# A change to a kernel

A Trainium2 kernel in raw Bass. Each change is traced through the code before it is run; then its result is given, and at the end why.

## The inputs

From the reference program:

~~~python
D_MODEL = 1024
BATCH = 1
SEQ = 512
DEPTH = 2
HEAD_DIM = 64
ROPE_THETA = 500000.0
NORM_EPS = 1e-6
Q_BLOCK = 128
A_HEADS = 4
A_Q_DIM = A_HEADS * 2 * HEAD_DIM
A_K_DIM = A_HEADS * 2 * HEAD_DIM
A_V_DIM = A_HEADS * 2 * HEAD_DIM
B_HEADS = 8
B_Q_DIM = B_HEADS * HEAD_DIM
B_KV_DIM = HEAD_DIM
IDX_HEADS = 4
IDX_DIM = 32
IDX_Q_DIM = IDX_HEADS * IDX_DIM
IDX_TOPK_MAX = 256
C_HEADS = 8
C_DIM = C_HEADS * HEAD_DIM
MOBA_BLOCK = 256
MOBA_TOPK = 3
MOBA_Q_CHUNK = 64
N_BRANCH = 3
BRANCH_WIDTH = 512
GATE_DIM = N_BRANCH * D_MODEL
IN_SPLIT = (A_Q_DIM, A_K_DIM, A_V_DIM,
            B_Q_DIM, B_KV_DIM, B_KV_DIM, IDX_Q_DIM, IDX_DIM, IDX_HEADS,
            C_DIM, C_DIM, C_DIM,
            GATE_DIM)
D_IN = (A_Q_DIM + A_K_DIM + A_V_DIM + B_Q_DIM + 2 * B_KV_DIM + IDX_Q_DIM + IDX_DIM
        + IDX_HEADS + 3 * C_DIM + GATE_DIM)
D_FF = -(-8 * D_MODEL // (3 * 256)) * 256
kernel_name = "hybrid_diff_dsa_moba_gated_block"
_drawn_inputs = setup_inputs
def setup_inputs(seed: int = 0) -> dict:
    key = jax.random.key(seed)
    ks = jax.random.split(key, 14)
    f32 = jnp.float32
    x = jax.random.normal(ks[0], (BATCH, SEQ, D_MODEL), f32)
    offset = jax.random.randint(ks[1], (BATCH, 1), 0, 1024, dtype=jnp.int32)
    positions = (offset + jnp.arange(SEQ, dtype=jnp.int32)[None, :]).astype(jnp.int32)
    w_in = jax.random.normal(ks[2], (DEPTH, D_MODEL, D_IN), f32) * D_MODEL ** -0.5
    w_branch = jax.random.normal(ks[3], (DEPTH, N_BRANCH, BRANCH_WIDTH, D_MODEL), f32) * BRANCH_WIDTH ** -0.5
    w_out = jax.random.normal(ks[4], (DEPTH, D_MODEL, D_MODEL), f32) * D_MODEL ** -0.5
    lambda_q1 = jax.random.normal(ks[5], (DEPTH, HEAD_DIM), f32) * 0.1
    lambda_k1 = jax.random.normal(ks[6], (DEPTH, HEAD_DIM), f32) * 0.1
    lambda_q2 = jax.random.normal(ks[7], (DEPTH, HEAD_DIM), f32) * 0.1
    lambda_k2 = jax.random.normal(ks[8], (DEPTH, HEAD_DIM), f32) * 0.1
    subln_g = 1.0 + 0.02 * jax.random.normal(ks[9], (DEPTH, 2 * HEAD_DIM), f32)
    norm_g = 1.0 + 0.02 * jax.random.normal(ks[10], (DEPTH, 4, D_MODEL), f32)
    w_ffn_in = jax.random.normal(ks[11], (DEPTH, D_MODEL, 2 * D_FF), f32) * D_MODEL ** -0.5
    w_ffn_out = jax.random.normal(ks[12], (DEPTH, D_FF, D_MODEL), f32) * D_FF ** -0.5
    return {"x": x, "positions": positions, "w_in": w_in, "w_branch": w_branch,
            "w_out": w_out, "lambda_q1": lambda_q1, "lambda_k1": lambda_k1,
            "lambda_q2": lambda_q2, "lambda_k2": lambda_k2, "subln_g": subln_g,
            "norm_g": norm_g, "w_ffn_in": w_ffn_in, "w_ffn_out": w_ffn_out}
def setup_inputs(seed=0):
    import zlib
    import numpy as np
    out = dict(_drawn_inputs(seed))
    spreads = {}
    factors = {}
    for name, (base, spread) in spreads.items():
        noise = np.random.default_rng([zlib.crc32(name.encode()), seed]).standard_normal(out[name].shape)
        drawn = base * np.exp(spread * noise) if base else spread * noise
        out[name] = __import__('jax').numpy.asarray(drawn.astype(out[name].dtype))
    for name, factor in factors.items():
        out[name] = (out[name] * factor).astype(out[name].dtype)
    return out
~~~

## The kernel

This version passes the check below. Parts that the changes do not touch are left out, as marked.

~~~python
import math
from contextlib import ExitStack
import numpy as np
import concourse.bass as bass
from concourse import mybir
from concourse.alu_op_type import AluOpType as ALU
P = 128
DEPTH, SEQ, D = 2, 512, 1024
KD = D // P
NT = SEQ // P
HD = 64
NPAIR = 4
WIDTH = 512
KW = WIDTH // P
FF = 2816
KF = FF // P
TOPK = min(256, SEQ // 4)
EPS = 1e-6
SCALE = HD ** -0.5
GCOLS = 2048
ARENA_KIB = 95
BIG = 1e30
TAKEN = -3e38
G_MISC = 0
G_QKV = (3, 13, 21)
G_GATE = (9, 17, 29)
G_BRANCH = (15, 27, 33)
G_OUT = 35
G_FIN = 39
G_FOUT = 61
NG = 72
T_MISC = 0
T_QKV = (4, 16, 28)
T_BRANCH = (20, 40, 48)
T_ATTENTION = (16, 28, 48)
T_FIN = 56
NTILE = 100
RING = 4
GATE_BANK = 3
NSUM = KD - 1
STAT_BANK = (4, 0)
SRING = 3
TILES_OF = dict([(0, 2), (1, 1), (2, 1)]
                + [(g, 2) for b, n in enumerate((6, 2, 6)) for g in range(G_QKV[b], G_QKV[b] + n)]
                + [(g, 4) for b in range(3) for g in (G_BRANCH[b], G_BRANCH[b] + 1)]
                + [(g, 2) for g in range(G_FIN, G_FOUT)])
TILE_DONE, NACC = [], 0
for _g in sorted(TILES_OF):
    for _i in range(TILES_OF[_g]):
        if _i == TILES_OF[_g] - 1:
            TILE_DONE.append(("group", _g))
        else:
            NACC += 1
            TILE_DONE.append(("tile", NACC))
ACC_FIN = TILE_DONE[T_FIN][1]
assert len(TILE_DONE) == NTILE
Y_DONE = ([("tile", m // 2 + 1) if m % 2 == 0 else ("group", G_OUT + m // 2) for m in range(KD)],
          [("tile", KD // 2 + m + 1) if m < KD - 1 else ("group", NG - 1) for m in range(KD)])
NY = KD // 2 + KD - 1
X0 = 16
ROPE_AT = (11, 15, 23)
NROPE = 23
NIDX = 3
UNITS = NPAIR * NT
NU = 3 * UNITS
MAPS = 2 * UNITS
NM = 3 * MAPS
ROUNDS = TOPK // 8
WMASK = [0, 2 * P, 5 * P, 9 * P]
NBC = 2 * UNITS
ITERATIONS = UNITS + 2
GATE_SPANS = (2, 2, 2, 2, 2, 2, 3, 3)
GATE_STEPS = [m * KD + KD * n // span for m, span in enumerate(GATE_SPANS) for n in range(span)] + [KD * KD]
assert len(GATE_STEPS) == ITERATIONS + 1
C_INV, C_SGN64, C_SGN32, NCONST = 0, 1, 2, 3
def lam_init(layer):
    return 0.8 - 0.6 * math.exp(-0.3 * layer)
def two_pi_parts():
    left, parts = 2 * math.pi, []
    for _ in range(3):
        step = 2.0 ** (math.floor(math.log2(left)) - 7)
        parts.append(math.floor(left / step) * step)
        left -= parts[-1]
    return parts + [left]
def trunk(nc, x_in, pos_in, w_in, lam_in, subg_in, g_in, const_in, out):
    f32, f32r, bf16, i32 = mybir.dt.float32, mybir.dt.float32r, mybir.dt.bfloat16, mybir.dt.int32
    ACT = mybir.ActivationFunctionType
    X = mybir.AxisListType.X
    ctx = ExitStack()
    with ctx:
        def sb(name, shape, dt=f32):
            return ctx.enter_context(nc.sbuf_tensor(name, shape, dt))
        def sem(name):
            return ctx.enter_context(nc.semaphore(name))
        x = sb("x", [P, KD, SEQ])
        hhi = sb("hhi", [P, KD, SEQ], f32r)
        hlo = sb("hlo", [P, KD, SEQ], f32r)
        raw = [sb(f"raw{s}", [P, GCOLS]) for s in range(2)]
        whi = [sb(f"whi{s}", [P, GCOLS], f32r) for s in range(2)]
        wlo = [sb(f"wlo{s}", [P, GCOLS], f32r) for s in range(2)]
        cos64, sin64, cos32, sin32 = (sb(n, [P, SEQ]) for n in ("cos64", "sin64", "cos32", "sin32"))
        tmp = [sb(f"tmp{i}", [P, SEQ]) for i in range(3)]
        ident = sb("ident", [P, P])
        identb = sb("identb", [P, P], bf16)
        causal = sb("causal", [P, P])
        causalb = sb("causalb", [P, P], bf16)
        ones = sb("ones", [P, P])
        const = sb("const", [P, NCONST])
        eps = sb("eps", [P, 1])
        half_pi = sb("half_pi", [P, 1])
        g_all = sb("g_all", [P, DEPTH, 4 * KD])
        g_cur = sb("g_cur", [P, 4 * KD])
        subg_all = sb("subg_all", [P, DEPTH, P])
        subg = sb("subg", [P, P])
        lam_s = sb("lam_s", [P, DEPTH, 2])
        neglam_all = sb("neglam_all", [P, DEPTH])
        neglam = sb("neglam", [P, 1])
        negmax = sb("negmax", [P, UNITS, 2])
        esum = sb("esum", [P, UNITS, 2])
        rinv = sb("rinv", [P, UNITS, 2])
        ratio = sb("ratio", [P, 1])
        dev = sb("dev", [P, NT])
        inv = sb("inv", [P, NT])
        ysq = sb("ysq", [P, UNITS])
        ystd = sb("ystd", [P, UNITS])
        yrs = sb("yrs", [P, UNITS])
        top8 = sb("top8", [P, 8])
        kb = sb("kb", [P, SEQ])
        sumsq = kb
        y0 = sb("y0", [P, SEQ])
        unused = sb("unused", [P, P])
        arena_at = -(-nc.sbuf_base // 32) * 32
        sb("arena", [P, ARENA_KIB * 256])
        assert nc.sbuf_base == arena_at + ARENA_KIB * 1024
        def at(name, kib, shape, dt=f32):
            return nc.alloc_sbuf_tensor_at(name, shape, dt, offset=arena_at + kib * 1024)
        lam_v = at("lam_v", 0, [P, DEPTH * 4, HD])
        q = at("q", 0, [P, NPAIR, SEQ])
        k = at("k", 8, [P, NPAIR, SEQ])
        v = at("v", 16, [P, NT, WIDTH])
        iq = at("iq", 24, [P, SEQ])
        ik = at("ik", 26, [P, SEQ])
        bvw = at("bvw", 28, [P, NT, P])
        maskb = at("maskb", 30, [P, WMASK[-1]], bf16)
        scores = at("scores", 33, [P, WMASK[-1]])
        ytok = at("ytok", 38, [P, UNITS, P])
        prob = [at(f"prob{i}", 46 + 4 * i, [P, 2, SEQ]) for i in range(2)]
        pt = [at(f"pt{i}", 54 + 4 * i, [P, 2, NT, P]) for i in range(2)]
        yhi = at("yhi", 46, [P, KW, SEQ], f32r)
        ylo = at("ylo", 54, [P, KW, SEQ], f32r)
        gate = at("gate", 62, [P, KD, SEQ])
        merged = at("merged", 78, [P, KD, SEQ])
        mhi = at("mhi", 0, [P, KD, SEQ], f32r)
        mlo = at("mlo", 16, [P, KD, SEQ], f32r)
        rs_res = at("rs_res", 88, [P, SEQ])
        res = [at(f"res{i}", 90 + 2 * i, [P, SEQ]) for i in range(2)]
        ahi = at("ahi", 0, [P, KF, SEQ], f32r)
        alo = at("alo", 44, [P, KF, SEQ], f32r)
        ps = ctx.enter_context(nc.psum_tensor("ps", [P, 8, SEQ], f32))
        lam_loaded, angle_loaded, small_loaded, stored = sem("lam_loaded"), sem("angle_loaded"), sem("small_loaded"), sem("stored")
        consts_made, lam_dots_ready, prelude_exp = sem("consts_made"), sem("lam_dots_ready"), sem("prelude_exp")
        angle_ready, sin_done = sem("angle_ready"), sem("sin_done")
        raw_full = [sem(f"raw_full{s}") for s in range(2)]
        whi_ready = [sem(f"whi_ready{s}") for s in range(2)]
        w_ready = [sem(f"w_ready{s}") for s in range(2)]
        group_done = [sem(f"group_done{s}") for s in range(2)]
        acc_ready = sem("acc_ready")
        acc_free = [sem(f"acc_free{b}") for b in range(RING)]
        sq_ready, sum_ready, stat_ready, std_ready = sem("sq_ready"), sem("sum_ready"), sem("stat_ready"), sem("std_ready")
        inv_ready, rs_ready = sem("inv_ready"), sem("rs_ready")
        pre_ready, hhi_ready, h_ready, x_ready = sem("pre_ready"), sem("hhi_ready"), sem("h_ready"), sem("x_ready")
        y_ready, y0_copied = sem("y_ready"), sem("y0_copied")
        rope_ready = sem("rope_ready")
        idx_ready, idx_used, mask_ready = sem("idx_ready"), sem("idx_used"), sem("mask_ready")
        s_ready, max_ready, exp_ready, diff_ready = sem("s_ready"), sem("max_ready"), sem("exp_ready"), sem("diff_ready")
        t_ready, pt0_ready, pt1_ready = sem("t_ready"), sem("pt0_ready"), sem("pt1_ready")
        o_ready, ytok_ready, ysq_ready, ystd_ready = sem("o_ready"), sem("ytok_ready"), sem("ysq_ready"), sem("ystd_ready")
        ynorm_ready, yt_ready, yhi_ready, y_split = sem("ynorm_ready"), sem("yt_ready"), sem("yhi_ready"), sem("y_split")
        m_split = sem("m_split")
        act_split = sem("act_split")
        gate_ready, gate_free, sig_ready = sem("gate_ready"), sem("gate_free"), sem("sig_ready")
        def add_squares(eng, l, n, c):
            eng.wait_ge(sq_ready, l * 4 * KD + n * KD + c + 1)
            eng.tensor_tensor(sumsq[:], sumsq[:] if c > 1 else tmp[0][:], tmp[c % 3][:], ALU.add).then_inc(sum_ready, 1)
        def units():
            for u in range(UNITS):
                yield u, u // NT, u % NT, (u % NT + 1) * P
        block = ctx.enter_context(nc.Block())
        @block.sync
        def _(sp):
            sp.dma_start(lam_v[:].rearrange("p l n -> p (l n)"), lam_in.to_broadcast([P, DEPTH * 4 * HD])).then_inc(lam_loaded, 16)
            sp.dma_start(const[:], const_in).then_inc(angle_loaded, 16)
            sp.dma_start(y0[:].bitcast(i32), pos_in.to_broadcast([P, SEQ])).then_inc(angle_loaded, 16)
            sp.dma_start(x[:], x_in).then_inc(x_ready, X0)
            sp.dma_start(raw[0][:], w_in[0]).then_inc(raw_full[0], 16)
            sp.dma_start(g_all[:], g_in).then_inc(small_loaded, 16)
            sp.dma_start(subg_all[:].rearrange("p l n -> p (l n)"), subg_in.to_broadcast([P, DEPTH * P])).then_inc(small_loaded, 16)
            sp.dma_start(raw[1][:], w_in[1]).then_inc(raw_full[1], 16)
            with sp.Fori(1, DEPTH * NG // 2) as j:
                for s in range(2):
                    sp.wait_ge(w_ready[s], j)
                    sp.dma_start(raw[s][:], w_in[bass.ds(j * 2 + s, 1), :, :].rearrange("g p n -> (g p) n")).then_inc(raw_full[s], 16)
            for c in range(KD):
                sp.wait_ge(x_ready, X0 + DEPTH * 2 * KD - KD + c + 1)
                sp.dma_start(out[:, c, :], x[:, c, :]).then_inc(stored, 16)
            sp.wait_ge(stored, 16 * KD)
        @block.gpsimd
        def _(pool):
            for t in (ident, identb, causal, causalb):
                pool.memset(t[:], 0.0).then_inc(consts_made, 1)
            pool.memset(ones[:], 1.0).then_inc(consts_made, 1)
            pool.memset(eps[:], EPS).then_inc(consts_made, 1)
            pool.memset(half_pi[:], math.pi / 2).then_inc(consts_made, 1)
            pool.wait_ge(consts_made, 7)
            for t in (ident, identb):
                pool.affine_select(out=t[:], in_=t[:], compare_op=ALU.not_equal, fill=1.0, base=0,
                                   pattern=[[-1, P]], channel_multiplier=1).then_inc(consts_made, 1)
            for t in (causal, causalb):
                pool.affine_select(out=t[:], in_=t[:], compare_op=ALU.is_ge, fill=-BIG, base=0,
                                   pattern=[[-1, P]], channel_multiplier=1).then_inc(consts_made, 1)
            def low_weights(l, n, s):
                pool.wait_ge(whi_ready[s], l * (NG // 2) + n + 1)
                pool.tensor_tensor(wlo[s][:], raw[s][:], whi[s][:].bitcast(f32), ALU.subtract).then_inc(w_ready[s], 1)
            def sum_squares(l, n):
                for c in range(1, KD):
                    pool.drain()
                    add_squares(pool, l, n, c)
            with pool.Fori(0, DEPTH) as l:
                sum_squares(l, 0)
                low_weights(l, 0, 0)
                low_weights(l, 0, 1)
                with pool.Fori(1, G_FIN // 2 + 1) as n:
                    for s in range(2):
                        low_weights(l, n, s)
                sum_squares(l, 2)
                with pool.Fori(G_FIN // 2 + 1, NG // 2) as n:
                    for s in range(2):
                        low_weights(l, n, s)
        @block.tensor
        def _(pe):
            pe.wait_ge(consts_made, 11)
            def group_wait(l, g):
                pe.wait_ge(w_ready[g % 2], l * (NG // 2) + g // 2 + 1)
            def bank_wait(l, t):
                if t >= RING:
                    pe.wait_ge(acc_free[t % RING], l * (NTILE // RING) + t // RING)
            def product(dst, terms, rhs, first=True, final=True):
                rhi, rlo = rhs
                n = len(terms)
                for i, (wh, wl, c) in enumerate(terms):
                    pe.matmul(dst, wh, rhi(c), start=(first and i == 0), stop=False)
                    pe.matmul(dst, wh, rlo(c), start=False, stop=False)
                    last = pe.matmul(dst, wl, rhi(c), start=False, stop=(final and i == n - 1))
                return last
            def cols(s, kk, width, c0, n):
                o = kk * width + c0
                return whi[s][:, o:o + n], wlo[s][:, o:o + n]
            h = (lambda c: hhi[:, c, :], lambda c: hlo[:, c, :])
            y = (lambda c: yhi[:, c, :], lambda c: ylo[:, c, :])
            m_ = (lambda c: mhi[:, c, :], lambda c: mlo[:, c, :])
            def two_tiles_as_ready(s, banks, chunk_ready, before, rhs, first_done):
                rhi, rlo = rhs
                for c in range(KD):
                    pe.wait_ge(chunk_ready, before + (c + 1))
                    for a, bank in enumerate(banks):
                        wh, wl = cols(s, c, 256, a * P, P)
                        pe.matmul(ps[:, bank, :], wh, rhi(c), start=(c == 0), stop=False, skip_group_check=True)
                        pe.matmul(ps[:, bank, :], wh, rlo(c), start=False, stop=False, skip_group_check=True)
                        last = pe.matmul(ps[:, bank, :], wl, rhi(c), start=False, stop=(c == KD - 1), skip_group_check=True)
                        if c == KD - 1:
                            last.then_inc(group_done[s] if a else first_done, 1)
            def feature_tiles(l, g, t, n=2, nk=KD, width=256, rhs=h, before_tile=None):
                group_wait(l, g)
                for i in range(n):
                    if before_tile:
                        before_tile(i)
                    bank_wait(l, t + i)
                    last = product(ps[:, (t + i) % RING, :],
                                   [(*cols(g % 2, kk, width, i * P, P), kk) for kk in range(nk)], rhs)
                    last.then_inc(group_done[g % 2] if i == n - 1 else acc_ready, 1)
            def token_tiles(l, g, t, ntile, per, width):
                group_wait(l, g)
                s = g % 2
                for i in range(ntile):
                    bank_wait(l, t + i)
                    for j in range(per):
                        tt = i * per + j
                        dst = ps[:, (t + i) % RING, j * width:(j + 1) * width]
                        for kk in range(KD):
                            hh, hl = (a[:, kk, tt * P:(tt + 1) * P] for a in (hhi, hlo))
                            wh, wl = (a[s][:, kk * 256:kk * 256 + width] for a in (whi, wlo))
                            pe.matmul(dst, hh, wh, start=(kk == 0), stop=False)
                            pe.matmul(dst, hh, wl, start=False, stop=False)
                            last = pe.matmul(dst, hl, wh, start=False, stop=(kk == KD - 1))
                    last.then_inc(group_done[s] if i == ntile - 1 else acc_ready, 1)
            def statistic(l, n):
                bank = STAT_BANK[n % 2]
                if n % 2:
                    pe.wait_ge(y0_copied, l * 2 + n // 2 + 1)
                pe.wait_ge(sum_ready, l * 4 * NSUM + (n + 1) * NSUM)
                for j in range(NT):
                    mm = pe.matmul(ps[:, bank, j:j + 1], sumsq[:, j * P:(j + 1) * P], ones[:, 0:1], start=True, stop=True)
                mm.then_inc(stat_ready, 1)
                pe.wait_ge(inv_ready, l * 4 + n + 1)
                for j in range(NT):
                    mm = pe.matmul(ps[:, bank, j * P:(j + 1) * P], inv[:, j:j + 1].to_broadcast([P, P]), ident[:],
                                   start=True, stop=True)
                mm.then_inc(rs_ready, 1)
            def indexer(l, i):
                pe.wait_ge(rope_ready, l * NROPE + NIDX)
                if i > 1:
                    pe.wait_ge(idx_used, l * (NT - 1) + i - 1)
                for hh in range(4):
                    r = slice(32 * hh, 32 * hh + 32)
                    mm = pe.matmul(ps[:, 4 + hh, 0:(i + 1) * P], iq[r, i * P:(i + 1) * P], ik[r, 0:(i + 1) * P],
                                   start=True, stop=True)
                mm.then_inc(idx_ready, 1)
            def logits(l, b, u, p, i, w):
                if b == 1 and i >= 1 and u < NT:
                    pe.wait_ge(mask_ready, l * (NT - 1) + i)
                for c in range(2):
# ... lines 322 to 327 left out
                    pe.matmul(ps[:, bank, 0:w], q[r, p, i * P:(i + 1) * P], kt, start=True, stop=False)
                    if b == 1 and i >= 1:
                        mm = pe.matmul(ps[:, bank, 0:w], identb[:], maskb[:, WMASK[i - 1]:WMASK[i]], start=False, stop=True)
                    else:
                        mm = pe.matmul(ps[:, bank, i * P:w], identb[:], causalb[:], start=False, stop=True)
                    mm.then_inc(s_ready, 1)
            def gate_steps(l, b, n):
                for step in range(GATE_STEPS[n], GATE_STEPS[n + 1]):
                    m, kk = step // KD, step % KD
                    g = G_GATE[b] + m // 2
                    if kk == 0 and m % 2 == 0:
                        group_wait(l, g)
                    if kk == 0 and m:
                        pe.wait_ge(gate_free, l * 3 * KD + (b * KD + m))
                    last = product(ps[:, GATE_BANK, :], [(*cols(g % 2, kk, 256, (m % 2) * P, P), kk)], h,
                                   first=kk == 0, final=kk == KD - 1)
                    if kk == KD - 1:
                        last.then_inc(group_done[g % 2] if m % 2 else gate_ready, 1)
            def pt_bank(b, u, c):
                return 4 + (u % 2 if b == 0 else c)
# ... lines 348 to 389 left out
            def to_features(l, b, pairs):
                for p in pairs:
                    if b == 0:
                        pe.wait_ge(ynorm_ready, l * NPAIR + p + 1)
                    else:
                        pe.wait_ge(ytok_ready, l * NU + b * UNITS + (p + 1) * NT)
                    if p >= 2:
                        pe.wait_ge(y_split, l * 3 * NPAIR + b * NPAIR + p - 1)
                    for i in range(NT):
                        mm = pe.transpose(ps[:, 4 + p % 2, i * P:(i + 1) * P], ytok[:, p * NT + i, :], ident[:])
                    mm.then_inc(yt_ready, 1)
            def branch_product(l, b):
                pe.wait_ge(y_split, l * 3 * NPAIR + (b + 1) * NPAIR)
                for half in range(2):
                    feature_tiles(l, G_BRANCH[b] + half, T_BRANCH[b] + 4 * half, n=4, nk=KW, width=512, rhs=y)
# ... lines 405 to 416 left out
                    feature_tiles(l, g + 3, t + 6)
                    token_tiles(l, g + 4, t + 8, 2, 2, 256)
                    token_tiles(l, g + 5, t + 10, 2, 2, 256)
            with pe.Fori(0, DEPTH) as l:
                statistic(l, 0)
                group_wait(l, G_MISC)
                two_tiles_as_ready(G_MISC % 2, (T_MISC, T_MISC + 1), h_ready, l * 2 * KD, h, acc_ready)
                feature_tiles(l, G_MISC + 1, T_MISC + 2, n=1)
                token_tiles(l, G_MISC + 2, T_MISC + 3, 1, NT, P)
                projections(l, 0)
                for b in range(3):
                    attention(l, b)
                    pe.wait_ge(gate_free, l * 3 * KD + (b + 1) * KD)
                    if b < 2:
                        projections(l, b + 1)
                    else:
                        to_features(l, b, range(NPAIR))
                    branch_product(l, b)
                for bank in range(RING):
                    pe.wait_ge(acc_free[bank], l * (NTILE // RING) + T_FIN // RING)
                for g in range(4):
                    group_wait(l, G_OUT + g)
                    s = (G_OUT + g) % 2
                    if g == 0:
                        two_tiles_as_ready(s, (0, 1), m_split, l * KD, m_, y_ready)
                        continue
                    for i in range(2):
                        last = product(ps[:, 2 * g + i, :], [(*cols(s, kk, 256, i * P, P), kk) for kk in range(KD)], m_)
                        last.then_inc(group_done[s] if i else y_ready, 1)
                statistic(l, 1)
                statistic(l, 2)
                with pe.Fori(0, KF // 2) as j:
                    for i in range(2):
                        g = G_FIN + i
                        s = g % 2
                        pe.wait_ge(w_ready[s], l * (NG // 2) + j + (g // 2 + 1))
                        for a in range(2):
                            pe.wait_ge(acc_free[2 * i + a], l * (NTILE // RING) + j + T_FIN // RING)
                        two_tiles_as_ready(s, (2 * i, 2 * i + 1), h_ready, l * 2 * KD + KD, h, acc_ready)
                def ffn_out(s, rhs, first, final):
                    order = [*range(RING, KD), *range(RING)] if first else range(KD)
                    for m in order:
                        if first and m < RING:
                            pe.wait_ge(acc_free[m], l * (NTILE // RING) + NTILE // RING)
                        for kk in range(2):
                            wh, wl = cols(s, kk, D, m * P, P)
                            ah, al = rhs(kk)
                            pe.matmul(ps[:, m, :], wh, ah, start=(first and kk == 0), stop=False, skip_group_check=True)
                            pe.matmul(ps[:, m, :], wh, al, start=False, stop=False, skip_group_check=True)
                            last = pe.matmul(ps[:, m, :], wl, ah, start=False, stop=(final and kk == 1), skip_group_check=True)
                        if m == order[-1]:
                            last.then_inc(group_done[s], 1)
                        elif final:
                            last.then_inc(y_ready, 1)
                def act_static(k0):
                    return lambda kk: (ahi[:, k0 + kk, :], alo[:, k0 + kk, :])
                group_wait(l, G_FOUT)
                pe.wait_ge(act_split, l * KF + 2)
                ffn_out(G_FOUT % 2, act_static(0), True, False)
                with pe.Fori(0, 4) as j:
                    for i in range(2):
                        g = G_FOUT + 1 + i
                        if i == 0:
                            pe.wait_ge(act_split, l * KF + KF)
                        pe.wait_ge(w_ready[g % 2], l * (NG // 2) + j + (g // 2 + 1))
                        ffn_out(g % 2, lambda kk: tuple(a[:, bass.ds(j * 4 + (2 + 2 * i + kk), 1), :].rearrange("p a n -> p (a n)")
                                                        for a in (ahi, alo)), False, False)
                for i in range(2):
                    g = G_FOUT + 9 + i
                    group_wait(l, g)
                    ffn_out(g % 2, act_static(KF - 4 + 2 * i), False, i == 1)
                statistic(l, 3)
        @block.scalar
        def _(act):
            act.wait_ge(consts_made, 11)
            act.wait_ge(lam_dots_ready, 1)
            act.activation(lam_s[:], lam_s[:], ACT.Exp).then_inc(prelude_exp, 1)
            for i, (signed_angle, cos, sin) in enumerate(((res[0], cos64, sin64), (res[1], cos32, sin32))):
                act.wait_ge(angle_ready, 2 * i + 1)
                act.activation(sin[:], signed_angle[:], ACT.Sin).then_inc(sin_done, 1)
                act.wait_ge(angle_ready, 2 * i + 2)
                act.activation(cos[:], cos[:], ACT.Sin, scale=-1.0, bias=half_pi[:]).then_inc(sin_done, 1)
            def square(l, n, c, src):
                if c >= 3:
                    act.wait_ge(sum_ready, l * 4 * NSUM + n * NSUM + c - 2)
                act.activation(tmp[c % 3][:], src, ACT.Square).then_inc(sq_ready, 1)
            def load_sqrt():
                act.activation(unused[:, 0:1], eps[:], ACT.Sqrt)
            def deviation(l, n):
                act.wait_ge(stat_ready, l * 4 + n + 1)
                act.activation(dev[:], ps[:, STAT_BANK[n % 2], 0:NT], ACT.Sqrt, scale=1.0 / D, bias=eps[:]).then_inc(std_ready, 1)
            def pre_norm(l, n):
                for c in range(KD):
                    act.wait_ge(x_ready, l * 2 * KD + (X0 + (c + 1 if n else c + 1 - KD)))
                    square(l, n, c, x[:, c, :])
                deviation(l, n)
                round_weights(l, G_FIN + 1 if n else G_MISC + 1)
                for c in range(KD):
                    act.wait_ge(pre_ready, l * 2 * KD + (n // 2) * KD + c + 1)
                    act.activation(hhi[:, c, :], tmp[1 + c % 2][:], ACT.Copy).then_inc(hhi_ready, 1)
            def result_norm(l, n):
                act.drain()
                load_sqrt()
                for m in range(KD):
                    if n == 1 and m % 2 == 0 and m:
                        round_weights(l, G_OUT + m // 2 + 1)
                    how, count = Y_DONE[n // 2][m]
                    if how == "group":
                        act.wait_ge(group_done[count % 2], l * (NG // 2) + count // 2 + 1)
                    else:
                        act.wait_ge(y_ready, l * NY + count)
                    square(l, n, m, ps[:, m, :])
                deviation(l, n)
            def tile_wait(l, t):
                how, count = TILE_DONE[t]
                if how == "group":
                    act.wait_ge(group_done[count % 2], l * (NG // 2) + count // 2 + 1)
                else:
                    act.wait_ge(acc_ready, l * NACC + count)
            def round_weights(l, g):
                s, n = g % 2, g // 2
                act.wait_ge(raw_full[s], (l * (NG // 2) + (n + 1)) * 16)
                if n:
                    act.wait_ge(group_done[s], l * (NG // 2) + n)
                act.activation(whi[s][:], raw[s][:], ACT.Copy).then_inc(whi_ready[s], 1)
            def exponentials(l, b, u, p, i, w):
                n = l * NU + b * UNITS + u
                for c in range(2):
                    act.wait_ge(max_ready, l * NM + (b * MAPS + 2 * u + c + 1))
                    if u >= 2:
                        act.wait_ge(t_ready, n - 1)
                    act.activation(prob[u % 2][:, c, 0:w], ps[:, (2 * u + c) % SRING, 0:w], ACT.Exp,
                                   bias=negmax[:, u, c:c + 1], accum_out=esum[:, u, c:c + 1]).then_inc(exp_ready, 1)
            def keep_gate(l, b, m):
                g = G_GATE[b] + m // 2
                if m % 2:
                    act.wait_ge(group_done[g % 2], l * (NG // 2) + g // 2 + 1)
                else:
                    act.wait_ge(gate_ready, l * 3 * KD // 2 + (b * KD // 2 + m // 2 + 1))
                act.activation(gate[:, m, :], ps[:, GATE_BANK, :], ACT.Copy).then_inc(gate_free, 1)
            def copy_transposed(l, b, u, p, i, w):
                n = l * NU + b * UNITS + u
                act.wait_ge(t_ready, n + 1)
                if u >= 2:
                    act.wait_ge(o_ready, n - 1)
                bank = 4 + (u % 2 if b == 0 else 0)
                act.activation(pt[u % 2][:, 0, 0:i + 1, :], ps[:, bank, 0:w].rearrange("p (k q) -> p k q", q=P),
                               ACT.Copy).then_inc(pt0_ready, 1)
            def values(l, b):
                g, t = G_QKV[b], T_QKV[b]
                round_weights(l, g + 4)
                round_weights(l, g + 5)
                for n in range(4):
                    tile_wait(l, t + 8 + n)
                    vg, hf = n // 2, n % 2
                    act.activation(v[:, 2 * hf:2 * hf + 2, vg * 256:(vg + 1) * 256],
                                   ps[:, (t + n) % RING, :].rearrange("p (t n) -> p t n", t=2), ACT.Copy)\
                       .then_inc(acc_free[(t + n) % RING], 1)
                    if hf:
                        round_weights(l, g + 6 + vg)
            def high_results(l, b, pairs):
                for p in pairs:
                    act.wait_ge(yt_ready, l * 3 * NPAIR + b * NPAIR + p + 1)
                    act.activation(yhi[:, p, :], ps[:, 4 + p % 2, :], ACT.Copy).then_inc(yhi_ready, 1)
            with act.Fori(0, DEPTH) as l:
                act.drain()
                load_sqrt()
                round_weights(l, G_MISC)
                pre_norm(l, 0)
                round_weights(l, 2)
                round_weights(l, 3)
                tile_wait(l, T_MISC + 3)
                act.activation(bvw[:].rearrange("p t n -> p (t n)"), ps[:, (T_MISC + 3) % RING, :], ACT.Copy)\
                   .then_inc(acc_free[(T_MISC + 3) % RING], 1)
                round_weights(l, 4)
                round_weights(l, G_QKV[0] + 2)
                round_weights(l, G_QKV[0] + 3)
                values(l, 0)
                for b in range(3):
                    g = G_GATE[b] + 6
                    every = list(units())
                    for n in range(UNITS + 3):
                        if n < UNITS:
                            exponentials(l, b, *every[n])
                        for m in range(KD):
                            if n < ITERATIONS and GATE_STEPS[n] <= m * KD + KD - 1 < GATE_STEPS[n + 1]:
                                keep_gate(l, b, m)
                        if 0 <= n - 1 < UNITS:
                            copy_transposed(l, b, *every[n - 1])
                        for m in range(1, KD, 2):
                            if n < ITERATIONS and GATE_STEPS[n] <= m * KD + KD - 1 < GATE_STEPS[n + 1]:
                                round_weights(l, G_GATE[b] + m // 2 + 2)
                        if b == 0 and n >= 3:
                            u = n - 3
                            if u:
                                act.wait_ge(ysq_ready, l * UNITS + u)
                            act.wait_ge(ytok_ready, l * NU + u + 1)
                            act.activation(unused[:], ytok[:, u, :], ACT.Square, accum_out=ysq[:, u:u + 1]).then_inc(ysq_ready, 1)
                    if b == 0:
                        act.wait_ge(ysq_ready, l * UNITS + UNITS)
                        act.activation(ystd[:], ysq[:], ACT.Sqrt, scale=1.0 / (2 * HD), bias=eps[:]).then_inc(ystd_ready, 1)
                    high_results(l, b, (0, 1))
                    if b < 2:
                        round_weights(l, g)
                    high_results(l, b, (2, 3))
                    act.wait_ge(gate_free, l * 3 * KD + (b + 1) * KD)
                    for m in range(KD):
                        act.activation(gate[:, m, :], gate[:, m, :], ACT.Sigmoid).then_inc(sig_ready, 1)
                    if b < 2:
                        round_weights(l, g + 1)
                    if b == 1:
                        values(l, 2)
                    round_weights(l, G_BRANCH[b] + 2)
                    round_weights(l, G_BRANCH[b] + 3)
                result_norm(l, 1)
                pre_norm(l, 2)
                with act.Fori(0, KF // 2) as j:
                    for i in range(2):
                        act.wait_ge(acc_ready, l * NACC + j * 2 + (ACC_FIN + i))
                        act.wait_ge(acc_free[2 * i + 1], l * (NTILE // RING) + j + T_FIN // RING)
                        act.activation(tmp[i][:], ps[:, 2 * i, :], ACT.Silu)\
                           .then_inc(acc_free[2 * i], 1)
                        s, n = (G_FIN + i) % 2, (G_FIN + i + 2) // 2
                        act.wait_ge(raw_full[s], (l * (NG // 2) + j + (n + 1)) * 16)
                        act.wait_ge(group_done[s], l * (NG // 2) + j + n)
                        act.activation(whi[s][:], raw[s][:], ACT.Copy).then_inc(whi_ready[s], 1)
                for g in range(G_FOUT + 2, NG):
                    round_weights(l, g)
                result_norm(l, 3)
        @block.vector
        def _(dve):
            parts = two_pi_parts()
            dve.wait_ge(lam_loaded, 16)
            lam4 = lam_v[:].rearrange("p (l v) d -> p l v d", v=4)
            lam_q, lam_k = lam4[:, :, 0:2, :], lam4[:, :, 2:4, :]
            lam_p = tmp[0][:, 0:DEPTH * 2 * HD].rearrange("p (l v d) -> p l v d", l=DEPTH, v=2)
            dve.tensor_tensor(lam_p, lam_q, lam_k, ALU.mult)
            dve.drain()
            dve.tensor_reduce(lam_s[:], lam_p, axis=X, op=ALU.add).then_inc(lam_dots_ready, 1)
            dve.wait_ge(angle_loaded, 16 * 2)
            angle, turns = res
            dve.tensor_copy(turns[:], y0[:].bitcast(i32))
            dve.drain()
            dve.tensor_scalar(angle[:], turns[:], const[:, C_INV:C_INV + 1], None, ALU.mult)
            dve.drain()
            magic = 1.5 * 2 ** 23
            dve.tensor_scalar(turns[:], angle[:], 1 / (2 * math.pi), magic, ALU.mult, ALU.add)
            dve.drain()
            dve.tensor_scalar(turns[:], turns[:], magic, None, ALU.subtract)
            dve.drain()
            for part in parts:
                dve.scalar_tensor_tensor(angle[:], turns[:], -part, angle[:], ALU.mult, ALU.add)
                dve.drain()
            dve.tensor_scalar(angle[:], angle[:], -3.1415925, 3.1415925, ALU.max, ALU.min)
            dve.drain()
            dve.stream_shuffle(turns[:], angle[:], [*range(16, 24), *range(8, 16), *range(8), *range(24, 32)])
            for a, cos, sgn in ((angle, cos64, C_SGN64), (turns, cos32, C_SGN32)):
                dve.drain()
                dve.tensor_scalar(a[:], a[:], const[:, sgn:sgn + 1], None, ALU.mult).then_inc(angle_ready, 1)
                dve.drain()
                dve.scalar_tensor_tensor(cos[:], a[:], -1.0, a[:], ALU.mult, ALU.max).then_inc(angle_ready, 1)
            dve.wait_ge(small_loaded, 16 * 2)
            dve.wait_ge(prelude_exp, 1)
# ... lines 680 to 686 left out
            def tile_wait(l, t):
                dve.drain()
                how, count = TILE_DONE[t]
                if how == "group":
                    dve.wait_ge(group_done[count % 2], l * (NG // 2) + count // 2 + 1)
                else:
                    dve.wait_ge(acc_ready, l * NACC + count)
            def rotate(l, t, dst, cos, sin, mask, scale=1.0):
                src = ps[:, t % RING, :]
                tile_wait(l, t)
                dve.scalar_tensor_tensor(tmp[2][:], src, scale, cos[:], ALU.mult, ALU.mult)
                dve.stream_shuffle(tmp[1][:], src, mask).then_inc(acc_free[t % RING], 1)
                dve.drain()
                dve.scalar_tensor_tensor(tmp[1][:], tmp[1][:], scale, sin[:], ALU.mult, ALU.mult)
                dve.drain()
                dve.tensor_tensor(dst, tmp[1][:], tmp[2][:], ALU.add).then_inc(rope_ready, 1)
            def inverse_deviation(l, n):
                dve.drain()
                dve.wait_ge(std_ready, l * 4 + n + 1)
                dve.reciprocal(inv[:], dev[:]).then_inc(inv_ready, 1)
            def pre_norm(l, n):
                inverse_deviation(l, n)
                dve.wait_ge(rs_ready, l * 4 + n + 1)
                rs = ps[:, STAT_BANK[0], :]
                at_ = l * 2 * KD + (n // 2) * KD
                for c in range(KD + 1):
                    if c < KD:
                        if c >= 2:
                            dve.wait_ge(hhi_ready, at_ + c - 1)
                            dve.wait_ge(h_ready, at_ + c - 1)
                        dve.scalar_tensor_tensor(tmp[1 + c % 2][:], x[:, c, :], g_cur[:, n * KD + c:n * KD + c + 1], rs,
                                                 ALU.mult, ALU.mult).then_inc(pre_ready, 1)
                    if c >= 1:
                        dve.wait_ge(hhi_ready, at_ + c)
                        dve.wait_ge(pre_ready, at_ + c)
                        dve.tensor_tensor(hlo[:, c - 1, :], tmp[1 + (c - 1) % 2][:], hhi[:, c - 1, :].bitcast(f32),
                                          ALU.subtract).then_inc(h_ready, 1)
            def result_norm(l, n):
# ... lines 725 to 734 left out
                for c in range(KD):
                    if c >= 2:
                        dve.wait_ge(x_ready, l * 2 * KD + (X0 + (n // 2) * KD + c - 1))
                    src = y0[:] if c == 0 else ps[:, c, :]
                    dve.scalar_tensor_tensor(res[c % 2][:], src, g_cur[:, n * KD + c:n * KD + c + 1], rs_res[:],
                                             ALU.mult, ALU.mult)
                    dve.drain()
                    dve.tensor_tensor(x[:, c, :], x[:, c, :], res[c % 2][:], ALU.add).then_inc(x_ready, 1)
            def index_scores(l, i):
                w = (i + 1) * P
# ... lines 745 to 760 left out
            def top_k_rounds(first, n):
                for r in range(first, first + n):
                    i = 1 + r // ROUNDS
                    score = scores[:, WMASK[i - 1]:WMASK[i]]
                    dve.drain()
                    dve.max(out=top8[:], in_=score)
                    dve.drain()
                    dve.match_replace(out=score, in_to_replace=top8[:], in_values=score, imm_value=TAKEN)
                    if r % ROUNDS == ROUNDS - 1:
                        dve.drain()
                        dve.tensor_scalar(maskb[:, WMASK[i - 1]:WMASK[i]], score, TAKEN / 2, -BIG, ALU.is_gt, ALU.mult)\
                           .then_inc(mask_ready, 1)
            def maxima(l, b, u, p, i, w):
                for c in range(2):
                    dve.drain()
                    m = 2 * u + c
                    dve.wait_ge(s_ready, l * NM + (b * MAPS + m + 1))
                    dve.tensor_reduce(negmax[:, u, c:c + 1], ps[:, m % SRING, 0:w], axis=X, op=ALU.max, negate=True)\
                       .then_inc(max_ready, 1)
            def after_exp(l, b, u, p, i, w):
                dve.drain()
                dve.wait_ge(exp_ready, l * NM + (b * MAPS + 2 * u + 2))
                dve.reciprocal(rinv[:, u, :], esum[:, u, :])
                if b == 0:
                    pr = prob[u % 2]
                    dve.drain()
                    dve.scalar_tensor_tensor(ratio[:], esum[:, u, 0:1], rinv[:, u, 1:2], neglam[:], ALU.mult, ALU.mult)
                    dve.drain()
                    dve.scalar_tensor_tensor(pr[:, 0, 0:w], pr[:, 1, 0:w], ratio[:], pr[:, 0, 0:w],
                                             ALU.mult, ALU.add).then_inc(diff_ready, 1)
            def copy_transposed(l, b, u, p, i, w):
                n = l * NU + b * UNITS + u
                dve.wait_ge(t_ready, n + 1)
                if u >= 2:
                    dve.wait_ge(o_ready, n - 1)
                dve.tensor_copy(pt[u % 2][:, 1, 0:i + 1, :], ps[:, 5, 0:w].rearrange("p (k q) -> p k q", q=P)).then_inc(pt1_ready, 1)
            def results(l, b, u, p, i, w):
                dve.wait_ge(o_ready, l * NU + b * UNITS + u + 1)
                o = ps[:, 6 + u % 2, :]
                if b == 0:
                    op = dve.tensor_scalar(ytok[:, u, :], o[:, 0:P], rinv[:, u, 0:1], None, ALU.mult)
                else:
                    for c in range(2):
                        op = dve.tensor_scalar(ytok[:, u, c * HD:(c + 1) * HD], o[:, c * HD:(c + 1) * HD],
                                               rinv[:, u, c:c + 1], None, ALU.mult)
                op.then_inc(ytok_ready, 1)
            def low_results(l, b, pairs):
                for p in pairs:
                    dve.wait_ge(yhi_ready, l * 3 * NPAIR + b * NPAIR + p + 1)
                    dve.tensor_tensor(ylo[:, p, :], ps[:, 4 + p % 2, :], yhi[:, p, :].bitcast(f32), ALU.subtract).then_inc(y_split, 1)
            def projections(l, b):
                for i in range(4):
                    rotate(l, T_QKV[b] + i, q[:, i, :], cos64, sin64, swap[64], SCALE)
                    if b and i in (1, 2):
                        low_results(l, b - 1, (2 * i - 2, 2 * i - 1))
                    if b == 0 and i in (1, 3):
                        index_scores(l, (i + 1) // 2)
                if b != 1:
                    for i in range(4):
                        rotate(l, T_QKV[b] + 4 + i, k[:, i, :], cos64, sin64, swap[64])
                        if b == 0 and i == 1:
                            index_scores(l, 3)
            with dve.Fori(0, DEPTH) as l:
# ... lines 824 to 834 left out
                for b in range(3):
                    every = list(units())
                    for n in range(ITERATIONS):
                        if 1 <= n <= UNITS:
                            after_exp(l, b, *every[n - 1])
                        if n < UNITS:
                            maxima(l, b, *every[n])
                        if b == 0 and n < 14:
                            top_k_rounds(20 + 2 * n, 2)
                        if b and 0 <= n - 1 < UNITS:
                            copy_transposed(l, b, *every[n - 1])
                        if n >= 2:
# ... lines 847 to 889 left out
def groups(a, width):
    kk = GCOLS // width
    kdim, n = a.shape
    a = a.reshape(kdim // (P * kk), kk, P, n // width, width)
    return a.transpose(3, 0, 2, 1, 4).reshape(-1, P, GCOLS)
# ... lines 895 to 914 left out
def constants():
    c = np.zeros((P, NCONST), np.float32)
    for n, sgn, first in ((64, C_SGN64, 0), (32, C_SGN32, 16)):
        rot = n // 4
        freq = np.power(np.float32(500000.0), -np.arange(rot // 2, dtype=np.float32) * np.float32(2.0) / np.float32(rot))
        for p in range(P):
            if first <= p % 32 < first + rot:
                c[p, C_INV] = freq[(p % 32 - first) % (rot // 2)]
            if p % n < rot:
                c[p, sgn] = -1.0 if p % n < rot // 2 else 1.0
    return c
def kernel(x, positions, w_in, w_branch, w_out, lambda_q1, lambda_k1, lambda_q2, lambda_k2, subln_g, norm_g,
# ... lines 927 to 931 left out
    arrays = {
        "x_in": np.ascontiguousarray(x[0].T.reshape(KD, P, SEQ).transpose(1, 0, 2)),
        "pos_in": np.ascontiguousarray(np.asarray(positions)),
        "w_in": weight_stream(w_in, w_branch, w_out, w_ffn_in, w_ffn_out),
# ... lines 936 to 942 left out
    args = [nc.dram_tensor(n, a.shape, mybir.dt.from_np(a.dtype), kind="ExternalInput").ap() for n, a in arrays.items()]
    out = nc.dram_tensor("out", (P, KD, SEQ), mybir.dt.float32, kind="ExternalOutput").ap()
# ... lines 945 to 949 left out
~~~

## The check

Each version is built for the chip and then run in the instruction-level simulator with its race detector on. The run must end, and the outputs must be finite and agree with the reference within bounds. A version can fail by a data race, a semaphore race, a deadlock, NaN or inf, wrong values, a read of memory that it has not written, or a refusal by the build. The simulator fills memory that was never written with NaN and refuses most reads of bytes that still belong to an earlier tile.

## Change 1, to the kernel above

~~~diff
--- before.py
+++ after.py
@@ -509,6 +509,8 @@
                 for c in range(KD):
                     act.wait_ge(x_ready, l * 2 * KD + (X0 + (c + 1 if n else c + 1 - KD)))
                     square(l, n, c, x[:, c, :])
+                    if n == 0 and c == 2:
+                        round_weights(l, G_MISC)
                 deviation(l, n)
                 round_weights(l, G_FIN + 1 if n else G_MISC + 1)
                 for c in range(KD):
@@ -581,7 +583,6 @@
             with act.Fori(0, DEPTH) as l:
                 act.drain()
                 load_sqrt()
-                round_weights(l, G_MISC)
                 pre_norm(l, 0)
                 round_weights(l, 2)
                 round_weights(l, 3)
~~~

### Trace

1. Hunk one adds, inside the scalar engine's `pre_norm`, `if n == 0 and c == 2: round_weights(l, G_MISC)`. It reads `raw[0]`, writes `whi[0]`, waits on `raw_full[0]` and increments `whi_ready[0]`. Hunk two deletes the same call ahead of `pre_norm(l, 0)`. No allocation, bank or shape changes.

2. Does the call still run exactly once per layer? `n` and `c` are Python integers, and `pre_norm` is called with n = 0 and n = 2. Only n = 0, c = 2 matches, so there is one emission in the body. `round_weights` is defined before the Fori traces it, and `pre_norm` already called it for `G_MISC + 1`. The operands are the old ones.

3. Is the order of `whi_ready[0]` kept? Slot 0 sees group 0 during the squares, then group 2 after `pre_norm`; slot 1 sees group 1 after `deviation`. The pool's `low_weights(l, 0, 0)` waits for `l * 36 + 1`, which is 1 in layer 0 and 37 in layer 1. Each count still names the same activation.

4. Can the new place close a cycle? The scalar queue is now square 0, 1, 2, round group 0, square 3. Square 3 waits for `sum_ready` at `l*28 + 1`, which the pool gives after squares 0 and 1. The pool does all of `sum_squares(l, 0)` before `low_weights(l, 0, 0)` and needs squares only. The round waits for `raw_full[0]` at 16 in layer 0, from an unconditional load. In layer 1 it waits for 37*16 = 592. That load is at j = 36 and waits for `w_ready[0]` at 36, group 70 of layer 0, which the pool finishes before its second `sum_squares(l, 0)`. PE's `statistic(l, 0)` sits after these and feeds none of them. No cycle forms.

5. With g // 2 = 0, `round_weights` skips `group_done`. In layer 1, is PE finished with `whi[0]` of group 70? The preceding `result_norm(0, 3)` ends its squares on `Y_DONE[1][7]`, group 71, waiting for `group_done[1]` at 36. Those matmuls follow group 70's, and matmuls complete in program order. The pool's reads of `whi[0]` for group 70 are covered by `w_ready[0]` at 36, through the 592 wait. The new place is later than the old one, so both still precede the write.

6. Squares 0 to 2 now run without the earlier `raw_full[0]` wait. Are the `tmp` buffers free? In layer 0, `tmp[0]` was the lambda product; its reduction gives `lam_dots_ready`, awaited at the top of the scalar program. In layer 1, the last sums of `result_norm(0, 3)` are covered: `deviation` waited for `stat_ready`, which PE gives after waiting for all seven sums. `sumsq` was read by those same matmuls.

7. Is `x` there? In layer 1, square 0 waits for 16 + 16 + 1 - 8 = 25, chunk 0's final add in layer 0 (16 + 8 + 1); square 2 waits for 27, chunk 2. In layer 0 the thresholds are 9, 10, 11, up to 16 for c = 7, against one DMA with `.then_inc(x_ready, X0)`, X0 = 16. The Trainium skill's DMA page says only the full 16 shows all the data landed. Formerly the `raw_full[0]` wait at 16, for a DMA behind `x` on SP, stood first; with 16 engines its strongly ordered increments covered `x` too. That cover is now gone for squares 0 to 2.

8. Does step 7 reach the check? If the simulator posts the DMA's increment as one step of 16, a wait at 9 is met only by the complete load, and no other increment reaches `x_ready` before it: the DVE's first add follows `statistic(l, 1)`. If it posts singly, square 0 could read before the load ends. The printed lines do not settle which, so this remains a possible fault rather than a certain one.

9. Does a Copy between squares disturb anything? It writes `whi[0]` only, and the table page names copy as filler in every set. `sq_ready` counts stay l*32 + c + 1. Square 3's `tmp[0]` reuse is still guarded by its own `sum_ready` wait. `eps` in `load_sqrt` was made before `consts_made` reached 11.

10. Weighing: counts, slot reuse and progress all close. The riskiest access is layer 0's square 0 reading `x` behind `x_ready` at 9; it is closed by the single `.then_inc(x_ready, X0)` if that lands whole. The forecast is a pass, with a data race on `x` as the remaining risk.

Verdict before the run: it passes the check (chance of passing: 85 in 100).

### Result

The version failed with a semaphore race.

~~~text
SemaphoreRace: Activation (I-4666) waits for semaphore $131 x_ready >= 9, which can be met part-way through SP (I-80) (incremented it to 16): on hardware the wait may pass before all of it has landed.
~~~

## Trying a fix

Step 7 found this: `x_ready >= 9` is the first `act.wait_ge` in `pre_norm(l, 0)`; SP's `.then_inc(x_ready, X0)` makes the 16. Step 8's single step is no cover. The repair must await `X0` before square 0, keeping group 0's round after square 2.

~~~diff
--- before.py
+++ after.py
@@ -581,4 +581,5 @@
                     act.wait_ge(yt_ready, l * 3 * NPAIR + b * NPAIR + p + 1)
                     act.activation(yhi[:, p, :], ps[:, 4 + p % 2, :], ACT.Copy).then_inc(yhi_ready, 1)
+            act.wait_ge(x_ready, X0)
             with act.Fori(0, DEPTH) as l:
                 act.drain()
~~~

The full 16 now precedes the waits at 9 to 15 on the scalar queue, so none can pass during the load. The DVE's adds to `x_ready` come after layer 0's squares, hence after this wait. The `x` load depends on no engine, so no deadlock appears, and layer 1 still uses 25 to 32. The remaining risk is another ordering that the early `raw_full[0]` wait supplied; the printed lines show none. Chance of passing: 93 in 100.

The patched version passed the check.

The run confirms that the full count, awaited ahead of the layer loop, satisfies the check; the patched version was not run on a chip. The patch cures the fault and keeps group 0's round after square 2. It gives up one overlap: `load_sqrt()` of layer 0 now also waits for `x`. The same wait between `load_sqrt()` and `pre_norm(l, 0)` would spare that, but no run tested that place.

## Why change 1 failed

The Trainium skill's DMA page gives the rule: up to 16 engines each post their own +1, and an intermediate count selects no chunk. Before the change, `round_weights(l, G_MISC)` waited for the full `raw_full[0]` ahead of the squares; both loads span 128 partitions, so likely 16 engines each, and that count also covered `x`. By the same page a chip could be harmed too: square 0 could read stale partitions (not run).

The trace in hindsight. Step 7 reached the fault: low thresholds, one DMA adding 16, and the lost `raw_full[0]` cover. It even cited the rule that only the full 16 counts. Step 8 then made the outcome depend on whether the simulator "posts the DMA's increment as one step of 16", which is no ground for closing a wait that the chip can pass early. Step 10 closed it on `.then_inc(x_ready, X0)` "if that lands whole", against the rule already cited.

The printed code was enough: after hunk two, nothing on the scalar queue ahead of layer 0's square 0 waits for the full count of `x` or of any load behind it, and 9 is less than 16. The check also lists a semaphore race among its failures. Step 10 named the leftover risk a data race, where the faulty object is the wait itself. The counts 592 in step 4 and 25 in step 7 hold.

To carry over. When a change moves or removes a wait on the semaphore of an SP load, list the earlier SP loads it also covered, and check that each is still covered before its first reader: by a wait for its own full increment, or by a wait for the full increment of a later load on the same queue that follows it on every engine it uses. A threshold below the full 16 proves nothing about which bytes have landed.
